# A change to a kernel

A Trainium2 kernel in raw Bass. Each change is traced through the code before it is run; then its result is given, and at the end why.

## The inputs

From the reference program:

~~~python
D_MODEL = 2048
BATCH = 1
SEQ = 512
DEPTH = 1
HEAD_DIM = 64
MIX_WIDTH = D_MODEL
NSA_HEADS = MIX_WIDTH // 2 // HEAD_DIM
NSA_KV_HEADS = NSA_HEADS // 4
NSA_GROUP = NSA_HEADS // NSA_KV_HEADS
SWA_HEADS = (MIX_WIDTH - NSA_HEADS * HEAD_DIM) // HEAD_DIM
SWA_KV_HEADS = SWA_HEADS // 8
SWA_GROUP = SWA_HEADS // SWA_KV_HEADS
CMP_LEN = 32
CMP_STRIDE = 16
CMP_HIDDEN = 4 * HEAD_DIM
SEL_BLOCK = 64
N_SEL = 16
NSA_WINDOW = 512
SWA_WINDOW = 128
NUM_BUCKETS = 32
REL_MAX_DISTANCE = 1024
N_BIAS_HEADS = NSA_HEADS + SWA_HEADS
D_FF = -(-8 * D_MODEL // (3 * 256)) * 256
QBLOCK = 128
RMS_EPS = 1e-5
NEG_INF = -1e30
FORCE_SCORE = 1e6
SPLIT_SIZES = (
    NSA_HEADS * HEAD_DIM,
    NSA_KV_HEADS * HEAD_DIM, NSA_KV_HEADS * HEAD_DIM,
    NSA_KV_HEADS * HEAD_DIM, NSA_KV_HEADS * HEAD_DIM,
    NSA_KV_HEADS * HEAD_DIM, NSA_KV_HEADS * HEAD_DIM,
    NSA_HEADS * 3,
    SWA_HEADS * HEAD_DIM,
    SWA_KV_HEADS * HEAD_DIM, SWA_KV_HEADS * HEAD_DIM,
)
def setup_inputs(seed: int = 0) -> dict:
    key = jax.random.key(seed)
    ks = jax.random.split(key, 18)
    f32 = jnp.float32
    nrm = lambda k, shape, s: jax.random.normal(k, shape, f32) * s
    return {
        "x": nrm(ks[0], (BATCH, SEQ, D_MODEL), 1.0),
        "rel_bias": nrm(ks[1], (NUM_BUCKETS, N_BIAS_HEADS), 0.5),
        "norm_mix": 1.0 + nrm(ks[2], (DEPTH, D_MODEL), 0.02),
        "norm_ffn": 1.0 + nrm(ks[3], (DEPTH, D_MODEL), 0.02),
        "w_in": nrm(ks[4], (DEPTH, D_MODEL, PROJ_WIDTH), D_MODEL ** -0.5),
        "b_in": nrm(ks[5], (DEPTH, PROJ_WIDTH), 0.02),
        "cmp_pos_k": nrm(ks[6], (DEPTH, CMP_LEN, HEAD_DIM), 0.1),
        "cmp_pos_v": nrm(ks[7], (DEPTH, CMP_LEN, HEAD_DIM), 0.1),
        "cmp_k_w1": nrm(ks[8], (DEPTH, CMP_LEN * HEAD_DIM, CMP_HIDDEN), (CMP_LEN * HEAD_DIM) ** -0.5),
        "cmp_k_w2": nrm(ks[9], (DEPTH, CMP_HIDDEN, HEAD_DIM), CMP_HIDDEN ** -0.5),
        "cmp_v_w1": nrm(ks[10], (DEPTH, CMP_LEN * HEAD_DIM, CMP_HIDDEN), (CMP_LEN * HEAD_DIM) ** -0.5),
        "cmp_v_w2": nrm(ks[11], (DEPTH, CMP_HIDDEN, HEAD_DIM), CMP_HIDDEN ** -0.5),
        "sinks": nrm(ks[12], (DEPTH, SWA_HEADS), 1.0),
        "w_out": nrm(ks[13], (DEPTH, MIX_WIDTH, D_MODEL), MIX_WIDTH ** -0.5),
        "w_gate": nrm(ks[14], (DEPTH, D_MODEL, D_FF), D_MODEL ** -0.5),
        "w_up": nrm(ks[15], (DEPTH, D_MODEL, D_FF), D_MODEL ** -0.5),
        "w_down": nrm(ks[16], (DEPTH, D_FF, D_MODEL), D_FF ** -0.5),
        "norm_final": 1.0 + nrm(ks[17], (D_MODEL,), 0.02),
    }
def setup_inputs(seed=0):
    import zlib
    import numpy as np
    out = dict(_drawn_inputs(seed))
    spreads = {}
    factors = {'norm_mix': 8.0,
     'norm_ffn': 4.053,
     'b_in': 2.941,
     'cmp_pos_k': 8.0,
     'sinks': 28.849,
     'norm_final': 8.004,
     'cmp_pos_v': 8.0}
    for name, (base, spread) in spreads.items():
        noise = np.random.default_rng([zlib.crc32(name.encode()), seed]).standard_normal(out[name].shape)
        drawn = base * np.exp(spread * noise) if base else spread * noise
        out[name] = __import__('jax').numpy.asarray(drawn.astype(out[name].dtype))
    for name, factor in factors.items():
        out[name] = (out[name] * factor).astype(out[name].dtype)
    return out
~~~

## The kernel

This version passes the check below. Parts that the changes do not touch are left out, as marked.

~~~python
import math
from contextlib import ExitStack
import numpy as np
import concourse.bass as bass
from concourse import mybir
F32 = mybir.dt.float32
F32R = mybir.dt.float32r
ALU = mybir.AluOpType
ACT = mybir.ActivationFunctionType
AX = mybir.AxisListType
P = 128
SEQ = 512
D_MODEL = 2048
HEAD_DIM = 64
NSA_HEADS = 16
# ... lines 16 to 29 left out
TT = SEQ // P
# ... lines 31 to 33 left out
UNIT = UNIT_KT * UNIT_COLS
RAW = 4
RING = 2
# ... lines 37 to 70 left out
HALF_TOK = SEQ // 2
HALF_K = D_MODEL // 2
HALF_COLS = UNIT_COLS // 2
HALF_KT = KT // 2
PIECE = 1024
W_RING = 4
# ... lines 77 to 86 left out
PIECE_AT = 48
LO_AT = RING * UNIT + P
# ... lines 89 to 104 left out
def out_arrived(g, role):
    slot = OUT_SLOTS[g][role]
    return sum(16 for past in OUT_SLOTS[:g + 1] for at in past.values() if at == slot)
# ... lines 108 to 121 left out
def arrived(n, role):
    slot = QUAD_SLOT[n][role]
    before = sum(16 for past in OUT_SLOTS for at in past.values() if at == slot)
    return before + sum(32 if DOWN0 <= g < GROUPS else 16
                        for g in range(n + 1) for at in QUAD_SLOT[g].values() if at == slot)
# ... lines 127 to 131 left out
ROUNDS = HEADS // 4
# ... lines 133 to 158 left out
def key_columns(kind, i):
    if kind == "b":
        return (0, [0]) if i == 0 else (P + 2 * P * (i - 1), [i - 1, i])
    return P * i * (i + 1) // 2, list(range(i + 1))
T_BANK = {"n": [(0, 0), (1, 0), (2, 0), (1, 384)], "b": [(0, 0), (0, 256), (1, 0), (1, 256)]}
T_SBUF = {"n": [0, 512, 1024, 896], "b": [0, 256, 512, 768]}
T_COPIES = {"n": [(0, 0, 512), (1, 512, 512), (2, 1024, 256)], "b": [(0, 0, 512), (1, 512, 384)]}
S_BANK = [(2, 0), (2, 256), (1, 0), (0, 0)]
# ... lines 167 to 196 left out
    return [m // MINIS_PER_RUN for m in minis_of(x) if m % MINIS_PER_RUN == MINIS_PER_RUN - 1]
V_B_ITEM = next(x for x, (kind, _) in enumerate(ITEMS)
                if kind == "c" and x >= MINI_STEP[MINIS_PER_RUN - 1])
def split_steps():
    steps = []
    for n, x in enumerate(OUT_AFTER):
        free = MINI_STEP[N_MINI - MINIS_PER_RUN + ITEMS[x][1] // 2 // MINI_KT] + 1
        steps.append(max(x + 4, free, steps[-1] if steps else 0))
        while steps.count(steps[-1]) > 2:
            steps[-1] += 1
    return steps
SPLIT_STEP = split_steps()
def splits_of(x):
    return [n for n, step in enumerate(SPLIT_STEP) if min(step, N_ITEMS + 2) == x]
def run_of(tile):
    return next((n for n, (_, t) in enumerate(MINI_RUNS) if t == tile), None)
def first_queries(r):
    return Q_B + 2 * (r - ROUNDS // 2) if 4 * r >= NSA_HEADS else Q_A + 2 * r
BIAS_W = SEQ + P
def build(nc, x, rel_bias, norm_mix, norm_ffn, w_in, b_in, cmp_pos_k, cmp_pos_v, cmp_k_w1,
          cmp_k_w2, cmp_v_w1, cmp_v_w2, sinks, w_out, w_gate, w_up, w_down, norm_final, out):
    x, out, b_in = x[0], out[0], b_in[0]
    w_in, w_out, w_gate, w_up, w_down = w_in[0], w_out[0], w_gate[0], w_up[0], w_down[0]
    x2_dram = nc.dram_tensor("x2_scratch", [TT, P, D_MODEL], F32).ap()
    h_dram = nc.dram_tensor("h_scratch", [CHUNKS, 7, P, 2, 4, HALF_TOK], F32).ap()
    bias_dram = nc.dram_tensor("bias_scratch", [HEADS, P, BIAS_W], F32)
    with ExitStack() as ctx:
        def sb(name, shape, dt=F32):
            return ctx.enter_context(nc.sbuf_tensor(name, shape, dt))
        def sem(name):
            return ctx.enter_context(nc.semaphore(name))
        ident = sb("ident", [P, P])
        ones = sb("ones", [P, P])
        vecs = sb("vecs", [P, P])
        stats = sb("stats", [P, 4, 3, TT])
        valid = sb("valid", [P, 1])
        squares_by_row = sb("squares_by_row", [P, TT, 4])
        cstats = sb("cstats", [P, 3, 2 * TT])
        sink_sb = sb("sink_sb", [P, 2, SWA_HEADS])
        raw = sb("raw", [P, RAW, UNIT])
        w_all = sb("w_all", [P, 2 * RING * UNIT + 2 * P], F32R)
        with ExitStack() as front:
            def first(name, shape, dt=F32):
                return front.enter_context(nc.sbuf_tensor(name, shape, dt))
            proj_q = first("proj_q", [P, K_S, SEQ])
            work = first("work", [P, 2048])
            act_hi = first("act_hi", [P, KT, SEQ], F32R)
            act_lo = first("act_lo", [P, KT, SEQ], F32R)
            proj_kv = first("proj_kv", [P, PROJ_TILES - K_S, SEQ])
            prob_x = first("prob_x", [P, NSA_COLS])
            mini_raw = first("mini_raw", [P, MINI_RAW, MINI])
            mini_hi = first("mini_hi", [P, MINI_RING, MINI], F32R)
            mini_lo = first("mini_lo", [P, MINI_RING, MINI], F32R)
# ... lines 250 to 255 stand in the diff
        X_AT = {name: PIECE_AT + (8 if name == "T3" else 48) for name in x_names}
        with ExitStack() as plain:
            x_plain = {name: plain.enter_context(nc.sbuf_tensor(
                f"x_plain_{name}", [P, X_SIZE + 128], F32)) for name in x_names}
        xc = {name: sb(f"x_{name}", [P, X_SIZE + 128], F32R) for name in x_names}
        def half_of(buf, name, half, at):
            size = X_SIZE // 2
            return buf[name][:, at + size * half:at + size * (half + 1)]
        w_hi = w_all[:, 0:RING * UNIT].rearrange("p (s c) -> p s c", s=RING)
        w_lo = w_all[:, LO_AT:LO_AT + RING * UNIT].rearrange("p (s c) -> p s c", s=RING)
        banks = [ctx.enter_context(nc.psum_tensor(f"bank{i}", [P, SEQ], F32)) for i in range(8)]
        SETS = [banks[0:4], banks[4:8]]
        def tile_of(t):
            return proj_q[:, t, :] if t < K_S else proj_kv[:, t - K_S, :]
        x_chunk = [proj_kv[:, 4 * s:4 * s + 4, :] for s in range(2)]
        x_stage = [proj_kv[:, 8 + s, :] for s in range(X_RING)]
        bias_rows = prob_x[0:HEADS, :]
        rel_rows = proj_q[0:HEADS, 9, 0:NUM_BUCKETS]
        rel_t = proj_q[0:HEADS, 9, 128:128 + NUM_BUCKETS]
        vec_rows = proj_q[:, 10, 0:P]
        w2k = proj_q[:, Q_A + 7, 0:4 * HEAD_DIM].rearrange("p (k r d) -> p k r d", k=2, r=2)
        w2v = proj_q[:, Q_A + 7, 4 * HEAD_DIM:6 * HEAD_DIM].rearrange("p (k d) -> p k d", k=2)
        square = [work[:, 0:512], work[:, 512:1024]]
        in_square = square + [proj_kv[:, 12 + s, :] for s in range(2)]
        sumsq = work[:, 1024:1536]
        rstd = work[:, 1536:2048]
        raw_flat = raw[:, :, :].rearrange("p a b -> p (a b)")
        w1 = [proj_q[:, 8 * s:8 * s + 8, :].rearrange("p a (j m) -> p (a j) m", m=CMP_HIDDEN)
              for s in range(2)]
        ROWS_C = NSA_KV * N_CMP
        blocks = [x_chunk[s].rearrange("p a b -> p (a b)")[:, 0:16 * ROWS_C].rearrange(
            "p (j h n) -> p j h n", j=16, h=NSA_KV) for s in range(2)]
        hidden = [tile_of(K_C + s)[0:ROWS_C, 0:CMP_HIDDEN] for s in range(2)]
        hid_k = tile_of(K_C)[:, 256:256 + 2 * ROWS_C].rearrange("p (k n) -> p k n", k=2)
        hid_v = proj_kv[:, V_C - K_S:V_C - K_S + 2, :].rearrange(
            "p k (h r c) -> p k h r c", h=NSA_KV, r=4)
        vc_pad = work[:, 0:NSA_KV * 4 * HEAD_DIM].rearrange("p (k h d) -> p k h d", k=NSA_KV, h=4)
        pT = [raw_flat[:, NSA_COLS * s:NSA_COLS * (s + 1)] for s in range(4)]
        tables = raw_flat[:, 5120:7168].rearrange("p (s c) -> p s c", s=4)
        pcT = raw_flat[:, 7168:7680]
        prob_c = raw_flat[:, 7680:8192].rearrange("p (i h c) -> p i h c", i=TT, h=4)
        prob_flat = proj_kv[:, K_C - K_S:PROJ_TILES - K_S, :].rearrange("p a b -> p (a b)")
        prob = [prob_flat[:, NSA_COLS * s:NSA_COLS * (s + 1)] for s in range(2)] + [prob_x[:, :]]
        pT_b = [raw_flat[:, 3 * UNIT * (s // 2) + 896 * (s % 2):][:, 0:896] for s in range(4)]
        tables_b = w_lo[:, 0, 1024:2048].bitcast(F32).rearrange("p (s c) -> p s c", s=4)
        score_c = work[:, 1024:1280].rearrange("p (i h c) -> p i h c", i=TT, h=2)
        x2 = proj_q[:, :, :].rearrange("p (i q) c -> p i (q c)", i=TT)
        x2_last = half_of(x_plain, "T1", 0, 0).rearrange("p (i h c) -> p i h c", i=TT, h=2)
        row_junk = work[:, 1536:2048].rearrange("p (h c) -> p h c", h=2)
        def x2_part(tok, half, g):
            at = HALF_K * half + HALF_COLS * g
            return x2[:, 2 * tok:2 * tok + 2, at:at + HALF_COLS]
        def x2_done(tok, half, g):
# ... lines 309 to 335 left out
        def a_tile(name, low, k, i):
            if name[0] == "S":
                return s_split(name, low)[:, k, P * i:P * (i + 1)]
            kh, at = int(name[2]) - 1, HALF_TOK * (int(name[1]) - 1) + P * i
            return (act_lo if low else act_hi)[:, HALF_KT * kh + k, at:at + P]
# ... lines 341 to 348 left out
        def piece_hi(p):
            at = PIECE_AT + (2048, 3072, 0, 1024)[p % W_RING]
            return w_all[:, at:at + PIECE]
        def piece_lo(p):
            at = LO_AT + PIECE_AT + (2048, 3072, 0, 1024)[p % W_RING]
            return w_all[:, at:at + PIECE]
# ... lines 355 to 386 left out
        def sums(name, half):
            at = PIECE_AT if name == "T2" else 0
            return half_of(x_plain, name, half, at).rearrange("p (q i c) -> p q i c", q=2, i=2)
# ... lines 390 to 454 left out
        masked = sem("masked")
# ... lines 456 to 508 left out
        rest_in = {name: sem(f"rest_in_{name}") for name in ("first", "others")}
# ... lines 510 to 536 left out
        def stack_sources(r):
# ... lines 538 to 547 left out
            kv = (r - ROUNDS // 2) // 2 if group_b else r
            f = 64 * (kv % 2)
            for n, t in enumerate([K_B] if group_b else [K_S + kv // 2, K_W + kv // 2]):
# ... lines 551 to 572 left out
        def rows(w, r0, kt, c0, cols):
            return w[bass.ds(r0, kt * P), bass.ds(c0, cols)].rearrange("(t p) c -> p t c", p=P)
        block = ctx.enter_context(nc.Block())
        @block.sync
        def _(sp):
# ... lines 578 to 611 left out
            sp.dma_start(sink_sb[:, 0, :], bass.AP(sinks.tensor, sinks.offset,
# ... lines 613 to 626 left out
            for step in range(8, N_IN):
# ... lines 628 to 635 left out
                if step < 16:
                    for c in (2 * COPIES * (step - 8), 2 * COPIES * (step - 8) + COPIES):
                        for h0, off in ((0, 0), (NSA_HEADS, BIAS_W)):
                            src = bias_rows[h0:h0 + NSA_HEADS, off:off + BIAS_W]
                            sp.dma_start(bias_dram.ap()[h0:h0 + NSA_HEADS, c:c + COPIES, :],
                                         bass.AP(src.tensor, src.offset,
                                                 [list(src.ap[0]), [0, COPIES], [1, BIAS_W]]))\
# ... lines 643 to 659 left out
            def load_table(h):
                if h % NSA_HEADS >= 4:
                    sp.wait_ge(masked, 4 * (last_item(h - 4) + 1))
                first = 0 if h < NSA_HEADS else 2 * P
                sp.dma_start((tables if h < NSA_HEADS else tables_b)[:, h % 4, :],
                             bass.AP(bias_dram, h * P * BIAS_W + P - 1 + first,
# ... lines 666 to 690 left out
            def load_rows(g):
                if g:
                    sp.wait_ge(y_in, 32 * g)
                for half in range(2):
                    at = HALF_K * half + HALF_COLS * g
                    sp.dma_start(x2[:, :, at:at + HALF_COLS],
                                 x[:, at:at + HALF_COLS].rearrange("(i p) c -> p i c", p=P))\
# ... lines 698 to 728 left out
            def save_x2(g):
                sp.wait_ge(tile_added, 4 * (g + 1))
                for half in range(2):
                    at = HALF_K * half + HALF_COLS * g
                    src = x2[:, :, at:at + HALF_COLS] if g < OUT_GROUPS - 1 else x2_last[:, :, half, :]
                    sp.dma_start(x2_dram[:, :, at:at + HALF_COLS].rearrange("i p c -> p i c"), src)\
# ... lines 735 to 854 left out
            sp.dma_start(g_final, bass.AP(norm_final.tensor, norm_final.offset,
# ... lines 856 to 864 left out
        def _(pool):
# ... lines 866 to 891 left out
            for block in range(FF_BLOCKS):
                up_times_gate(block, c22_made, 1, 1)
                up_times_gate(block, c12_made, 0, 1)
                if block < LAST_BLOCK:
# ... lines 896 to 898 left out
                    h_add(block, 0, (1, 1), (0, 1), (1, 1), ALU.add)
                    h_add(block, 1, (0, 1), (0, 0), (0, 1), ALU.subtract)
                    h_add(block, 2, (0, 0), (1, 1), (0, 0), ALU.subtract)
                up_times_gate(block, c21_made, 1, 0)
                if block < LAST_BLOCK:
                    pool.wait_ge(h_made, 3 * block + 3)
                    pool.wait_ge(h_lo_done, 7 * block + 6)
                    h_add(block, 3, (1, 0), (1, 0), (0, 0), ALU.subtract)
# ... lines 907 to 914 left out
        def _(act):
# ... lines 916 to 928 left out
            def input_tile(k):
                ps = SETS[1][k % 4]
# ... lines 931 to 933 left out
                nc.scalar.activation(act_hi[:, k, :], ps[:, :], ACT.Copy,
                                     scale=g_mix[:, k:k + 1])
                nc.scalar.activation(x_stage[k % X_RING], ps[:, :], ACT.Copy).then_inc(x_staged, 1)
# ... lines 937 to 1010 left out
            def exps(x):
                kind, h = ITEMS[x]
                if kind == "c":
                    act.wait_ge(masked, 4 * x + 4)
                    p = prob_c[:, :, h % 4:h % 4 + 2, :]
# ... lines 1016 to 1018 left out
                for i in range(TT):
                    act.wait_ge(masked, 4 * x + i + 1)
# ... lines 1021 to 1327 left out
        def _(dve):
            chain = [0]
            def then(ins):
                chain[0] += 1
                ins.then_inc(dve_chain, 1)
                dve.wait_ge(dve_chain, chain[0])
            def split_lo(step, i=0, per=0):
# ... lines 1335 to 1337 left out
                nc.vector.tensor_tensor(w_lo[:, step % RING, 0:n], raw[:, step % RAW, 0:n],
                                        w_hi[:, step % RING, 0:n].bitcast(F32), ALU.subtract)\
                  .then_inc(lo_done, 1)
            def add_square(k, n):
# ... lines 1342 to 1345 left out
                else:
                    dve.wait_ge(square_added, n)
                    nc.vector.tensor_tensor(sumsq, sumsq, sq, ALU.add).then_inc(square_added, 1)
            def first_split_lo(t):
# ... lines 1350 to 1354 left out
                nc.vector.tensor_tensor(w_lo[:, 0, cols], raw[:, 0, cols],
                                        w_hi[:, 0, cols].bitcast(F32), ALU.subtract)\
                  .then_inc(first_lo if t < UNIT_KT - 1 else lo_done, 1)
            def input_tile(k):
                dve.wait_ge(x_staged, k + 1)
                nc.vector.scalar_tensor_tensor(act_lo[:, k, :], SETS[1][k % 4][:, :],
                                               g_mix[:, k:k + 1], act_hi[:, k, :].bitcast(F32),
                                               ALU.mult, ALU.subtract).then_inc(act_lo_done, 1)
            def newton(mean, root_of, y, t, made=None, count=1):
                then(nc.vector.reciprocal(y, root_of))
                then(nc.vector.tensor_tensor(t, y, y, ALU.mult))
                then(nc.vector.tensor_tensor(t, t, mean, ALU.mult))
                then(nc.vector.tensor_scalar(t, t, -0.5, 1.5, ALU.mult, ALU.add))
                if made is None:
                    then(nc.vector.tensor_tensor(y, y, t, ALU.mult))
# ... lines 1370 to 1372 left out
            def mean_square(bank, n):
                dve.wait_ge(sum_ready, n)
                dve.wait_ge(square_added, KT * n)
                nc.vector.tensor_scalar(sumsq, bank[:, :], 1.0 / D_MODEL, RMS_EPS, ALU.mult, ALU.add)\
# ... lines 1377 to 1388 left out
            def mini_lo_of(m):
                dve.wait_ge(mini_hi_done, m + 1)
                nc.vector.tensor_tensor(mini_lo[:, m % MINI_RING, :], mini_raw[:, m % MINI_RAW, :],
                                        mini_hi[:, m % MINI_RING, :].bitcast(F32), ALU.subtract)\
# ... lines 1393 to 1399 left out
            nc.vector.memset(kc_hi[:, :, :].bitcast(F32), 0.0).then_inc(ones_made, 1)
            nc.vector.memset(kc_lo[:, :, :].bitcast(F32), 0.0).then_inc(ones_made, 1)
# ... lines 1402 to 1424 left out
            then(nc.vector.memset(bias_rows[:, 0:2 * BIAS_W], MASKED))
# ... lines 1426 to 1430 left out
            for b, d0, d1 in runs:
                n = d1 - d0 + 1
                last = nc.vector.tensor_copy(bias_rows[:, SEQ - 1 - d1:SEQ - d0],
                                             rel_t[:, b:b + 1].to_broadcast([HEADS, n]))
            last.then_inc(bias_built, 1)
            for b, d0, d1 in runs:
                d1 = min(d1, SWA_WINDOW - 1)
                if d0 <= d1:
                    n = d1 - d0 + 1
                    last = nc.vector.tensor_copy(
                        bias_rows[:, BIAS_W + SEQ - 1 - d1:BIAS_W + SEQ - d0],
                        rel_t[:, b:b + 1].to_broadcast([HEADS, n]))
# ... lines 1443 to 1446 left out
            def make_blocks(s):
                for t in range(2):
                    for half in range(2):
                        src = tile_of((K_C, V_C)[s] + t)[64 * half:64 * half + 64, :]
                        for lp in range(2):
                            for jj in range(2):
                                v = src[:, CMP_STRIDE * jj + lp:]
                                v = bass.AP(src.tensor, v.offset,
                                            [list(src.ap[0]), [2, 8], [CMP_STRIDE, N_CMP]])
                                pv = pos[s][64 * half:64 * half + 64, :]
                                pv = bass.AP(pv.tensor, pv.offset + CMP_STRIDE * jj + lp,
                                             [list(pv.ap[0]), [2, 8], [0, N_CMP]])
                                last = nc.vector.tensor_tensor(
                                    blocks[s][64 * lp:64 * lp + 64, 8 * jj:8 * jj + 8, 2 * t + half, :],
                                    v, pv, ALU.add)
                last.then_inc(blocks_made, 1)
            def prepare(step):
# ... lines 1464 to 1466 left out
                elif step == 10:
                    then(nc.vector.memset(hid_v, 0.0))
                    then(nc.vector.memset(vc_pad, 0.0))
                    then(nc.vector.memset(score_c, MASKED))
# ... lines 1471 to 1474 left out
                elif step == 15:
                    dve.wait_ge(gate_exp, 1)
                    g_rows = tile_of(GATE)[0:N_GATES, :]
                    then(nc.vector.tensor_scalar(g_rows, g_rows, 1.0, None, ALU.add))
                    nc.vector.reciprocal(g_rows, g_rows).then_inc(gate_made, 1)
                elif step == 14:
                    dve.wait_ge(prep_pe, PREP["hidT1"])
                    for k in range(2):
                        for r in range(4):
                            last = nc.vector.tensor_copy(
                                hid_v[:, k, :, r, 0:N_CMP],
                                banks[6][:, ROWS_C * k:ROWS_C * (k + 1)].rearrange(
                                    "p (h n) -> p h n", h=NSA_KV))
                    last.then_inc(hid_copied, 1)
                elif step == 16:
                    dve.wait_ge(prep_pe, PREP["kc"])
                    dve.wait_ge(ones_made, 4)
                    kc_ps = banks[7][:, 0:ROWS_C].rearrange("p (h n) -> p h n", h=NSA_KV)
                    then(nc.vector.tensor_copy(kc_hi[:, :, 0:N_CMP], kc_ps))
                    nc.vector.tensor_tensor(kc_lo[:, :, 0:N_CMP], kc_ps,
                                            kc_hi[:, :, 0:N_CMP].bitcast(F32), ALU.subtract)\
                      .then_inc(kc_made, 1)
                elif step == 17:
                    dve.wait_ge(prep_pe, PREP["gates"])
                    dve.wait_ge(valid_made, 1)
                    then(nc.vector.tensor_copy(gates[:, :, :].rearrange("p i g -> p (i g)"),
                                               banks[5][:, 0:TT * N_GATES]))
                    g_c = gates[:, 0, :].rearrange("p (h b) -> p h b", b=3)[:, :, 0:1]
                    nc.vector.tensor_scalar(g_c, g_c, valid[:, 0:1], None, ALU.mult)\
                      .then_inc(gate_made, 1)
                    dve.wait_ge(prep_pe, PREP["vc"])
                    for h in range(4):
                        last = nc.vector.tensor_copy(
                            vc_pad[32 * h:32 * h + 32, :, h, :],
                            banks[4][32 * h:32 * h + 32, 0:NSA_KV * HEAD_DIM].rearrange(
                                "p (k d) -> p k d", k=NSA_KV))
                    last.then_inc(kc_made, 1)
            def copy_v(n):
                _, t, bank = V_TILES[n]
                dve.wait_ge(prep_pe, PREP[f"v{n}"])
                nc.vector.tensor_copy(tile_of(t), bank[:, :]).then_inc(v_copied, 1)
            def stack_lo_of(r, part=None):
                first, last = stack_part(r, part)
                if PLACE[r] >= 2 and first == 0:
                    dve.wait_ge(scored, 4 * first_item(ORDER[PLACE[r] - 1]))
                for k, (n, src, hi, dst, scale) in enumerate(stack_sources(r)[1]):
                    if not first < n <= last:
                        continue
                    if r == 0 and k in (4, 7):
                        mini_lo_of(MINI_RING + (k > 4))
                    dve.wait_ge(stack_hi, STACK_BEFORE[PLACE[r]] + n)
                    nc.vector.scalar_tensor_tensor(dst, src, scale, hi.bitcast(F32), ALU.mult,
                                                   ALU.subtract).then_inc(stack_lo, 1)
            def mask_scores(x):
                kind, h = ITEMS[x]
                if kind == "c":
                    dve.wait_ge(scored, 4 * x + 4)
                    for o in range(2):
# ... lines 1533 to 1554 stand in the diff
                if kind != "w":
                    dve.wait_ge(table_sem(h), table_count(h))
                if n >= 3:
                    dve.wait_ge(first_transposed, ITEM_OF[n - 3] + 1)
                    if ITEMS[ITEM_OF[n - 3]][0] != "b":
                        dve.wait_ge(third_transposed, THIRD_BEFORE[ITEM_OF[n - 3]] + 1)
                if n >= 4:
                    dve.wait_ge(normed, NORM_BEFORE[ITEM_OF[n - 4]] + TT)
                for i in range(TT):
                    off, keys = key_columns(kind, i)
                    cols = P * len(keys)
                    dve.wait_ge(scored, 4 * x + max(2, i + 1))
                    b, at = S_BANK[i]
                    first = banks[b][:, at:at + cols]
                    init = 3e38
                    tab = tables[:, h % 4, SEQ - cols:SEQ]
                    if kind == "b":
                        init = sink_sb[:, 1, h - NSA_HEADS:h - NSA_HEADS + 1]
                        tab = tables_b[:, h % 4, 2 * P - cols:2 * P]
                    nc.vector.tensor_tensor_reduce(
                        prob[n % 3][:, off:off + cols], first, tab, 1.0, init, ALU.add, ALU.min, stats[:, n % 4, 0, i:i + 1])\
                      .then_inc(masked, 1)
            def normalise(x):
                kind, h = ITEMS[x]
                if kind == "c":
                    p = prob_c[:, :, h % 4:h % 4 + 2, :]
                    dve.wait_ge(exped, EXP_BEFORE[x] + 1)
                    total = cstats[:, 1, :].rearrange("p (i h) -> p i h", i=TT)
                    rec = cstats[:, 2, :].rearrange("p (i h) -> p i h", i=TT)
                    then(nc.vector.tensor_reduce(total, p, AX.X, ALU.add))
                    then(nc.vector.reciprocal(rec, total))
                    g = gates[:, :, 3 * h:3 * h + 6].rearrange("p i (h b) -> p i h b", b=3)[:, :, :, 0]
                    then(nc.vector.tensor_tensor(rec, rec, g, ALU.mult))
                    nc.vector.tensor_tensor(p, p, rec.unsqueeze(3).to_broadcast([P, TT, 2, 32]),
                                            ALU.mult).then_inc(normed, 1)
                    return
                n = HEAD_INDEX[x]
                dve.wait_ge(exped, EXP_BEFORE[x] + (5 if kind == "b" else 4))
                total, rec = stats[:, n % 4, 1, :], stats[:, n % 4, 2, :]
                if kind == "b":
                    then(nc.vector.tensor_tensor(total, total, rec, ALU.add))
                    last = nc.vector.reciprocal(rec, total)
                else:
                    then(nc.vector.reciprocal(rec, total))
                    g = 3 * h + (1 if kind == "s" else 2)
                    last = nc.vector.tensor_tensor(rec, rec, gates[:, :, g], ALU.mult)
                last.then_inc(factor_made, 1)
                dve.wait_ge(factor_made, n + 1)
                for i in range(TT):
                    off, keys = key_columns(kind, i)
                    p = prob[n % 3][:, off:off + P * len(keys)]
                    nc.vector.tensor_scalar(p, p, rec[:, i:i + 1], None, ALU.mult)\
                      .then_inc(normed, 1)
# ... lines 1608 to 1615 left out
            def waiting_lo(n):
                t = ITEMS[OUT_AFTER[n]][1] // 2
                dve.wait_ge(oa_hi, n + 1)
                nc.vector.tensor_tensor(act_lo[:, t, :], proj_q[:, t, :],
                                        act_hi[:, t, :].bitcast(F32), ALU.subtract)\
# ... lines 1621 to 1632 left out
            nc.vector.memset(prob_c, 0.0).then_inc(prep_done, 1)
# ... lines 1634 to 1659 left out
            def s_sum_of(n):
# ... lines 1661 to 1667 left out
                a, b, op = {"S1": (a_rows("A21"), a_rows("A22"), ALU.add),
                            "S2": (s_sum("S1"), a_rows("A11"), ALU.subtract),
                            "S4": (a_rows("A12"), s_sum("S2"), ALU.subtract),
                            "S3": (a_rows("A11"), a_rows("A21"), ALU.subtract)}[S_ORDER[n]]
                nc.vector.tensor_tensor(s_sum(S_ORDER[n]), a, b, op).then_inc(s_made, 1)
            def s_lo_of(n):
# ... lines 1674 to 1676 left out
                nc.vector.tensor_tensor(s_split(S_ORDER[n], 1), s_sum(S_ORDER[n]),
                                        s_split(S_ORDER[n], 0).bitcast(F32), ALU.subtract)\
                  .then_inc(s_lo, 1)
            def out_piece_lo(g, k):
                p, name, part = 14 * (g - 1) + k, OUT_PRODUCTS[k // 2], k % 2
                dve.wait_ge(piece_hi_done, p + 1)
                nc.vector.tensor_tensor(piece_lo(p),
                                        out_quad(g, OUT_QUAD[name])[:, PIECE * part:PIECE * (part + 1)],
                                        piece_hi(p).bitcast(F32), ALU.subtract)\
                  .then_inc(piece_lo_done, 1)
            def out_sum(g, step):
# ... lines 1688 to 1690 left out
                if step == 1:
                    there("B11")
                    there("B12")
                    nc.vector.tensor_tensor(q["B12"], q["B12"], q["B11"], ALU.subtract)\
                      .then_inc(w_sum1, 1)
                elif step == 2:
# ... lines 1697 to 1699 left out
                    nc.vector.tensor_tensor(q["B12"], q["B22"], q["B12"], ALU.subtract)\
                      .then_inc(w_sum2, 1)
                elif step == 3:
                    dve.wait_ge(w_sum2, g)
                    dve.wait_ge(piece_lo_done, out_done(g, "P1"))
                    nc.vector.tensor_tensor(q["B11"], q["B12"], q["B11"], ALU.subtract)\
                      .then_inc(w_sum3, 1)
                else:
                    dve.wait_ge(w_sum3, g)
                    dve.wait_ge(piece_lo_done, out_done(g, "P6"))
                    nc.vector.tensor_tensor(q["B12"], q["B21"], q["B12"], ALU.subtract)\
                      .then_inc(w_sum4, 1)
            def add_bank(dst, a, bank):
                return nc.vector.tensor_tensor(dst, a, out_rows(bank), ALU.add)
            def add_rest(g, n):
# ... lines 1715 to 1721 left out
                nc.vector.tensor_tensor(r, r, out_u, ALU.add).then_inc(rest_added, 1)
# ... lines 1723 to 1741 left out
            def out_c22(g):
# ... lines 1743 to 1746 left out
                then(add_bank(r, r, out_bank(g, "P7")))
# ... lines 1748 to 1791 left out
            def piece_lo_of(n, k):
                p = P0[n] + k
                dve.wait_ge(piece_hi_done, p + 1)
                nc.vector.tensor_tensor(piece_lo(p), piece_raw(n, k), piece_hi(p).bitcast(F32),
                                        ALU.subtract).then_inc(piece_lo_done, 1)
            def row_mean_of(half):
                mean = stats[:, 0, 0, 2 * half:2 * half + 2]
                dve.wait_ge(row_squared, 14 + 2 * half)
                then(nc.vector.tensor_reduce(mean, squares_by_row[:, 2 * half:2 * half + 2, :], AX.X,
                                             ALU.add))
                nc.vector.tensor_scalar(mean, mean, 1.0 / D_MODEL, RMS_EPS, ALU.mult, ALU.add)\
# ... lines 1803 to 1826 left out
            def x_lo_of(name, part):
                cols = slice(PIECE * part, PIECE * (part + 1))
                where = "T2" if name == "B12" else name
                nc.vector.tensor_tensor(x_lo(where)[:, cols], x_full(name)[:, cols],
                                        x_hi(where)[:, cols].bitcast(F32), ALU.subtract)\
# ... lines 1832 to 1842 left out
            def t_sum(n, dst, a, b):
# ... lines 1844 to 1847 left out
                nc.vector.tensor_tensor(x_full(dst), x_full(a), x_full(b), ALU.subtract)\
# ... lines 1849 to 1858 left out
            def u_and_v(n):
# ... lines 1860 to 1862 left out
                nc.vector.tensor_tensor(u_sum[n % 2], u_sum[n % 2], banks[s + 1][:, :], ALU.add)\
# ... lines 1864 to 1867 left out
                nc.vector.tensor_tensor(v_sum, u_sum[n % 2], banks[s + 2][:, :], ALU.add)\
                  .then_inc(v_made, 1)
            def c22(n):
                dve.wait_ge(piece_done, P0[n] + 10)
                dve.wait_ge(v_made, OUT_GROUPS - 1 + n)
                nc.vector.tensor_tensor(gate_or_up(n, 1, 1), v_sum, banks[4 * (n % 2) + 3][:, :],
                                        ALU.add).then_inc(c22_made, 1)
            def c12(n):
                dve.wait_ge(piece_done, P0[n] + 12)
                nc.vector.tensor_tensor(gate_or_up(n, 0, 1), v_sum, banks[4 * (n % 2) + 1][:, :],
                                        ALU.add).then_inc(c12_made, 1)
            def c21(n):
                dve.wait_ge(piece_done, P0[n] + 14)
                nc.vector.tensor_tensor(gate_or_up(n, 1, 0), u_sum[n % 2],
                                        banks[4 * (n % 2) + 3][:, :], ALU.add).then_inc(c21_made, 1)
# ... lines 1883 to 1888 left out
            def h_lo_of(block, j):
                if block == LAST_BLOCK:
                    f, t = ((0, 0), (1, 1), (0, 1), (1, 0))[j]
                    hi = h_last[:, f, t, :, :].rearrange("p a c -> p (a c)")
                    dst = quarters_r[:, f, t, :, :].rearrange("p a c -> p (a c)")
                else:
                    f, t = ((0, 0), (1, 1), (1, 1), (0, 1), (0, 0), (1, 0), (1, 0))[j]
                    hi = h_stage[:, (7 * block + j) % 2, 0, :]
                    dst = h_stage[:, (7 * block + j) % 2, 1, :]
                dve.wait_ge(h_hi_done, 7 * block + j + 1)
                nc.vector.tensor_tensor(dst, quarter(f, t), hi.bitcast(F32), ALU.subtract)\
                  .then_inc(h_lo_done, 1)
            def w_up_sum(n, step):
                if step == 1:
                    for role in ("A21", "A22"):
                        dve.wait_ge(quad_in[QUAD_SLOT[n][role]], arrived(n, role))
                    nc.vector.tensor_tensor(quad(n, "A21"), quad(n, "A21"), quad(n, "A22"), ALU.add)\
                      .then_inc(w_sum1, 1)
                elif step == 2:
                    dve.wait_ge(w_sum1, OUT_GROUPS - 1 + n)
                    dve.wait_ge(piece_lo_done, P0[n] + 2)
                    nc.vector.tensor_tensor(quad(n, "A11"), quad(n, "A21"), quad(n, "A11"),
                                            ALU.subtract).then_inc(w_sum2, 1)
                elif step == 3:
                    dve.wait_ge(w_sum2, OUT_GROUPS - 1 + n)
                    dve.wait_ge(piece_lo_done, P0[n] + 4)
                    nc.vector.tensor_tensor(quad(n, "A21"), quad(n, "A22"), quad(n, "A11"),
                                            ALU.subtract).then_inc(w_sum3, 1)
                else:
                    dve.wait_ge(w_sum3, OUT_GROUPS - 1 + n)
                    dve.wait_ge(piece_lo_done, P0[n] + 8)
                    nc.vector.tensor_tensor(quad(n, "A11"), quad(n, "A12"), quad(n, "A11"),
                                            ALU.subtract).then_inc(w_sum4, 1)
            def w_down_sum(n, step):
                if step == 1:
                    for role in ("B11", "B12"):
                        dve.wait_ge(quad_in[QUAD_SLOT[n][role]], arrived(n, role))
                    nc.vector.tensor_tensor(quad(n, "B12"), quad(n, "B12"), quad(n, "B11"),
                                            ALU.subtract).then_inc(w_sum1, 1)
                elif step == 2:
# ... lines 1929 to 1931 left out
                    nc.vector.tensor_tensor(quad(n, "B12"), quad(n, "B22"), quad(n, "B12"),
                                            ALU.subtract).then_inc(w_sum2, 1)
                elif step == 3:
                    dve.wait_ge(w_sum2, OUT_GROUPS - 1 + n)
                    nc.vector.tensor_tensor(quad(n, "B11"), quad(n, "B12"), quad(n, "B11"),
                                            ALU.subtract).then_inc(w_sum3, 1)
                else:
                    dve.wait_ge(w_sum3, OUT_GROUPS - 1 + n)
                    dve.wait_ge(piece_lo_done, P0[n] + 8)
                    nc.vector.tensor_tensor(quad(n, "B12"), quad(n, "B21"), quad(n, "B12"),
                                            ALU.subtract).then_inc(w_sum4, 1)
# ... lines 1943 to 2001 left out
            def add_product(n, e):
# ... lines 2003 to 2012 left out
                for i in range(2):
                    if chunk == 0 and e < 2:
                        last = nc.vector.tensor_copy(dst[:, q, i, :], banks[first + i][:, :])
                    else:
                        last = nc.vector.tensor_tensor(dst[:, q, i, :], dst[:, q, i, :],
                                                       banks[first + i][:, :], ALU.add)
                last.then_inc(p_added, 1)
            def unit_lo_of(dq):
                dve.wait_ge(unit_hi, dq + 1)
                nc.vector.tensor_tensor(last_lo[dq], slot_flat(QUAD_SLOT[GROUPS][dq]),
                                        last_hi[dq].bitcast(F32), ALU.subtract).then_inc(unit_lo, 1)
            def flat(t):
                return t.rearrange("p q i c -> p (q i c)")
            def add_sums(dst, a):
                nc.vector.tensor_tensor(flat(dst), flat(dst), flat(a), ALU.add).then_inc(parts_made, 1)
# ... lines 2028 to 2065 left out
            def y_of(i, dq):
                dve.wait_ge(rows_done, 4 * i + dq + 1)
                y = y_rows[i // 2][dq % 2][:, dq // 2, i % 2, :]
                nc.vector.tensor_tensor(y, y, last_bank(i, dq)[:, :], ALU.add).then_inc(y_made, 1)
            for i in range(TT):
# ... lines 2071 to 2082 left out
                then(nc.vector.tensor_reduce(mean, squares_by_row[:, i, :], AX.X, ALU.add))
                nc.vector.tensor_scalar(mean, mean, 1.0 / D_MODEL, RMS_EPS, ALU.mult, ALU.add)\
# ... lines 2085 to 2097 left out
        def _(pe):
# ... lines 2099 to 2184 left out
                        pe.wait_ge(biased, tiles_before(3))
                        pe.wait_ge(hid_copied, 2)
                    elif s == 1:
                        pe.wait_ge(kc_made, 1)
                    elif s == 2:
                        pe.wait_ge(kc_made, 2)
                    elif s == 3:
                        pe.wait_ge(gate_made, 2)
                    else:
                        pe.wait_ge(mini_biased, 2)
                    for j in range(TT):
                        last = nc.tensor.transpose(bank[:, P * j:P * (j + 1)],
                                                   tile_of(t)[:, P * j:P * (j + 1)], ident[:, :])
                last.then_inc(prep_pe, 1)
            pe.wait_ge(ident_made, 1)
            pe.wait_ge(norm_in, 16)
            nc.tensor.transpose(banks[0][:, 0:KT], vec_rows[32:32 + KT, :],
                                ident[32:32 + KT, 32:32 + KT]).then_inc(setup_pe, 1)
            transpose_input(0)
            pe.wait_ge(vecs_ready, 1)
            for step in range(3):
                in_unit(step)
            pe.wait_ge(act_lo_done, KT)
            pe.wait_ge(consts_in, 16 * CONSTS)
            nc.tensor.transpose(SETS[1][1][:, 0:P], vec_rows, ident[:, :]).then_inc(setup_pe, 1)
            pe.wait_ge(rel_in, 16 * 2)
            nc.tensor.transpose(SETS[1][2][0:HEADS, 0:NUM_BUCKETS], rel_rows,
                                ident[0:NUM_BUCKETS, 0:NUM_BUCKETS]).then_inc(setup_pe, 1)
            pe.wait_ge(ones_made, 1)
            sum_squares(SETS[1][0], 1)
            in_unit(3)
            pe.wait_ge(vecs_ready, 3)
            pe.wait_ge(rel_read, 1)
            pe.wait_ge(mean_ready, 1)
            for step in range(4, N_IN):
                if step == 8:
                    pe.wait_ge(gelu_done, 1)
                if step == 12:
                    pe.wait_ge(gelu_done, 2)
                in_unit(step)
                for name in PREP_AFTER.get(step, ()):
                    pe.wait_ge(bank_read, tiles_before(IN_UNITS[step][0]))
                    prepare(name)
            def score(x):
                kind, h = ITEMS[x]
                slot = (PLACE[h // 4] + 1) % 2
                if x == first_item(h // 4):
                    pe.wait_ge(stack_lo, STACK_BEFORE[PLACE[h // 4] + 1])
                def queries(head, i):
                    at = SEQ * (head % 4) + P * i
                    return w_hi[:, slot, at:at + P]
                if kind == "c":
                    if x >= 1:
# ... lines 2238 to 2248 stand in the diff
                for i in range(TT):
                    b, to = S_BANK[i]
# ... lines 2251 to 2257 stand in the diff
                    n = 2 * P if kind == "b" else max(2 * P, P * (i + 1))
                    for at in (k_hi + SEQ, k_hi):
                        last = nc.tensor.matmul(banks[b][:, to:to + n], queries(h, i),
                                                w_lo[:, slot, at + k0:at + k0 + n],
                                                start=at != k_hi, stop=at == k_hi)
                    last.then_inc(scored, 1)
            def transpose_first(x):
                kind, h = ITEMS[x]
                pe.wait_ge(copied, COPY_BEFORE[x])
                if THIRD_BEFORE[x]:
                    pe.wait_ge(third_copied, THIRD_BEFORE[x])
                if x > V_B_ITEM:
                    pe.wait_ge(v_copied, 5)
                if kind == "c":
                    pe.wait_ge(normed, NORM_BEFORE[x] + 1)
                    for i in range(TT):
                        last = nc.tensor.transpose(
                            banks[T_AT[0]][:, P * i:P * (i + 1)],
                            prob_c[:, i, :, :].rearrange("p h c -> p (h c)"), ident[:, :])
                    last.then_inc(first_transposed, 1)
                    return
                n = HEAD_INDEX[x]
                where = T_BANK["b" if kind == "b" else "n"]
                for i in range(TT):
                    pe.wait_ge(normed, NORM_BEFORE[x] + i + 1)
                    off, keys = key_columns(kind, i)
                    for m, j in enumerate(keys):
                        b, col = where[j]
                        col += P * (i - j)
                        if b < 2:
                            last = nc.tensor.transpose(banks[T_AT[b]][:, col:col + P],
                                                       prob[n % 3][:, off + P * m:off + P * (m + 1)],
                                                       ident[:, :])
                last.then_inc(first_transposed, 1)
            def transpose_third(x):
                n = HEAD_INDEX[x]
                pe.wait_ge(copied, COPY_BEFORE[x] + 1)
                for i in (2, 3):
                    off, _ = key_columns("s", i)
                    last = nc.tensor.transpose(banks[T_AT[2]][:, P * (i - 2):P * (i - 1)],
                                               prob[n % 3][:, off + 2 * P:off + 3 * P], ident[:, :])
                last.then_inc(third_transposed, 1)
            def products(x):
                kind, h = ITEMS[x]
                h -= h % 2
                pe.wait_ge(copied, COPY_BEFORE[x + 1])
                if THIRD_BEFORE[x + 1]:
                    pe.wait_ge(third_copied, THIRD_BEFORE[x + 1])
                if kind in "cb":
                    pe.wait_ge(o_hi, sum(y < x for y in OUT_AFTER))
                if kind == "c":
                    for e in range(2):
                        last = nc.tensor.matmul(banks[O_AT][64 * e:64 * e + 64, :],
# ... lines 2311 to 2315 left out
                kv = (h - NSA_HEADS) // 8 if kind == "b" else h // 4
                v = tile_of({"s": V_S, "w": V_W, "b": V_B}[kind] + (0 if kind == "b" else kv // 2))
                for j in range(TT):
                    cols = min(2 * P, SEQ - P * j) if kind == "b" else SEQ - P * j
                    at = T_SBUF["b" if kind == "b" else "n"][j]
                    for e in range(2):
                        slot = (n - 1 + e) % 4
                        vcol = P * j + 64 * (kv % 2)
                        last = nc.tensor.matmul(
                            banks[O_AT][64 * e:64 * e + 64, P * j:P * j + cols],
                            v[:, vcol:vcol + 64], pT_of(x)[slot][:, at:at + cols],
# ... lines 2327 to 2407 left out
            for x in range(N_ITEMS + 3):
# ... lines 2409 to 2418 left out
                if x == N_ITEMS + 1:
                    pe.wait_ge(masked, 4 * N_ITEMS)
# ... lines 2421 to 2424 left out
            def turn(name):
# ... lines 2426 to 2432 left out
                for j in range(4):
# ... lines 2434 to 2436 left out
                    for t in (2 * j, 2 * j + 1):
                        for i in range(2):
                            at = HALF_TOK * (t % 2) + P * i
                            last = nc.tensor.transpose(
                                bank[:, at:at + P],
# ... lines 2442 to 2628 left out
~~~

## The check

Each version is built for the chip and then run in the instruction-level simulator with its race detector on. The run must end, and the outputs must be finite and agree with the reference within bounds. A version can fail by a data race, a semaphore race, a deadlock, NaN or inf, wrong values, a read of memory that it has not written, or a refusal by the build. The simulator fills memory that was never written with NaN and refuses most reads of bytes that still belong to an earlier tile.

## Change 1, to the kernel above

~~~diff
--- before.py
+++ after.py
@@ -250,6 +250,9 @@
             gates = first("gates", [P, TT, N_GATES])
             kc_hi, kc_lo = (w_all[:, at:at + P].rearrange("p (h c) -> p h c", h=NSA_KV)
                             for at in (RING * UNIT, LO_AT + RING * UNIT))
+        def kc_both(kv):
+            hi = kc_hi[:, kv, :]
+            return bass.AP(hi.tensor, hi.offset, [list(hi.ap[0]), [LO_AT, 2], list(hi.ap[1])])
         late = sb("late", [P, K_S * SEQ + 2048], F32R)
         x_names = sorted(X_PLACE, key=X_PLACE.get)
         X_SIZE = 2 * HALF_KT * HALF_TOK
@@ -1533,22 +1536,25 @@
                         dve.wait_ge(table_sem(h + o), table_count(h + o))
                     if PREVIOUS_C[x] is not None:
                         dve.wait_ge(first_transposed, PREVIOUS_C[x] + 1)
-                    ps = banks[0][:, 0:256].rearrange("p (i h c) -> p i h c", i=TT, h=2)
+                    ps = banks[0][:, :].rearrange("p (i h s c) -> p i h s c", i=TT, h=2, s=2)
+                    both = prob_c[:, :, h % 4:h % 4 + 2, :]
                     for i in range(TT):
                         n = 8 * i + 7
                         tab = tables[:, h % 4:h % 4 + 2, :]
                         tab = bass.AP(tab.tensor, tab.offset + SEQ - P - P * i + CMP_LEN - 1,
                                       [list(tab.ap[0]), [SEQ, 2], [CMP_STRIDE, n]])
-                        last = nc.vector.tensor_tensor(score_c[:, i, :, 0:n], ps[:, i, :, 0:n], tab,
-                                                       ALU.add)
-                        if i < TT - 1:
+                        last = nc.vector.tensor_tensor(score_c[:, i, :, 0:n], ps[:, i, :, 0, 0:n],
+                                                       tab, ALU.add)
+                        if i < 2:
                             last.then_inc(masked, 1)
                     then(last)
                     least = cstats[:, 0, :].rearrange("p (i h) -> p i h", i=TT)
-                    then(nc.vector.tensor_reduce(least, score_c, AX.X, ALU.min))
+                    nc.vector.tensor_tensor(both, score_c, ps[:, :, :, 1, :], ALU.add)\
+                      .then_inc(masked, 1)
+                    dve.wait_ge(masked, 4 * x + 3)
+                    then(nc.vector.tensor_reduce(least, both, AX.X, ALU.min))
                     nc.vector.tensor_tensor(
-                        prob_c[:, :, h % 4:h % 4 + 2, :],
-                        least.unsqueeze(3).to_broadcast([P, TT, 2, 32]), score_c, ALU.subtract)\
+                        both, least.unsqueeze(3).to_broadcast([P, TT, 2, 32]), both, ALU.subtract)\
                       .then_inc(masked, 1)
                     return
                 n = HEAD_INDEX[x]
@@ -2238,11 +2244,9 @@
                         pe.wait_ge(masked, 4 * x)
                     for i in range(TT):
                         for e in range(2):
-                            at = 64 * i + 32 * e
-                            nc.tensor.matmul(banks[0][:, at:at + 32], queries(h + e, i),
-                                             kc_lo[:, h // 4, :], start=True, stop=False)
-                            last = nc.tensor.matmul(banks[0][:, at:at + 32], queries(h + e, i),
-                                                    kc_hi[:, h // 4, :], start=False, stop=True)
+                            at = P * i + 64 * e
+                            last = nc.tensor.matmul(banks[0][:, at:at + 64], queries(h + e, i),
+                                                    kc_both(h // 4), start=True, stop=True)
                         last.then_inc(scored, 1)
                     return
                 k_hi = 2 * SEQ if kind == "w" else 0
@@ -2251,7 +2255,7 @@
                     if ITEMS[x - 1][0] != "c":
                         pe.wait_ge(masked, 4 * (x - 1) + max(2, i + 1))
                     elif i == TT - 1:
-                        pe.wait_ge(masked, 4 * x)
+                        pe.wait_ge(masked, 4 * (x - 1) + 3)
                     elif x >= 2:
                         pe.wait_ge(masked, 4 * (x - 2) + max(2, i + 1))
                     k0 = max(0, P * (i - 1)) if kind == "b" else 0
~~~

### Trace

1. Hunks in order.
- Hunk 1 adds `kc_both(kv)`, an access pattern on `w_all` with dims `[partition], [LO_AT, 2], [1, 32]`, starting at `kc_hi[:, kv, :]`.
- Hunk 2 (`mask_scores`, kind "c") views all of `banks[0]` as (i, h, s, c). It names `both` = `prob_c[:, :, h%4:h%4+2, :]`, adds the s=1 half in a new `tensor_tensor` into `both`, moves one `masked` increment from i=2 to that instruction, adds `dve.wait_ge(masked, 4*x+3)`, and runs the reduce and subtract on `both`.
- Hunk 3 (`score`, kind "c") replaces two 32-column matmuls with one 64-column matmul at `at = P*i + 64*e` in `banks[0]`.
- Hunk 4 lowers the wait before the i=3 matmul of the item after a "c" item from `4*x` to `4*(x-1)+3`.

2. `kc_both` addresses. `kc_hi` starts at `RING*UNIT`, `kc_lo` at `LO_AT + RING*UNIT`, so the step `LO_AT` takes s=0 to hi and s=1 to lo, 32 columns each (P / 4). The row of `w_all` is `2*RING*UNIT + 2*P`. The lo block ends at `RING*UNIT + P + RING*UNIT + P`, exactly the row end, so the step stays inside one partition. `raw_flat` is indexed to 8192 with RAW = 4, and `piece_lo` reaches `LO_AT + 48 + 4096`, which points to UNIT = 2048 and `LO_AT` = 4224. The Trainium skill, SBUF — State Buffer, gives a 16-bit step field failing at 32768 elements; 4224 fits. Both blocks are memset whole and then filled in columns `0:N_CMP` at prepare step 16, under the name `w_all`.

3. Matmul output. `at` runs 0, 64 (i=0), 128, 192 (i=1), up to 384, 448 (i=3), ending at column 512: one bank of 512 fp32. The moving operand has 2 × 32 = 64 elements, equal to the output width. The view `(i h s c)` has strides 128, 64, 32, 1, matching `P*i + 64*e + 32*s`. Every matmul has `start=True, stop=True`. The Trainium skill, PSUM — Partial Sum Buffer, states that such a matmul clears written-bits over the bank but not data; nothing accumulates here, so the earlier columns keep their values.

4. Is bank 0 free over columns 256..512 when the "c" matmuls start? `pe.wait_ge(masked, 4*x)` needs all four increments of item x-1, whose i=3 read of `banks[0]` (`S_BANK[3] = (0, 0)`, 512 columns) is the fourth. If x-1 is also "c", its fourth follows its third, the last PSUM reader. The wider write is covered by that wait.

5. `masked` count for a "c" item. Before: i=0,1,2 and the final subtract, four. After: i=0, i=1 give 4x+1, 4x+2; i=2 gives none; i=3 goes through `then(last)` on `dve_chain`; the new add gives 4x+3; the subtract gives 4x+4. Still four per item, all from VectorE, so `act.wait_ge(masked, 4*x+4)`, `load_table`'s `4*(last_item+1)` and `4*N_ITEMS` keep their meaning. `dve.wait_ge(masked, 4*x+3)` waits on the instruction just above it and cannot block.

6. Hunk 4. Item x follows "c" item x-1. Its i=3 matmul writes `banks[0]`. The PSUM readers of item x-1 are four adds and the new add, which posts `4*(x-1)+3`. The new add issues after `then(last)` waited for the i=3 add, the same chain that already carried `score_c` rows 0..2 to the old reduce. The reduce and subtract read only `both` and `least` in SBUF. Value `4*(x-1)+3` therefore marks the last read of bank 0. For x=1 the wait is 3, met by the new add of item 0. The i<3 matmuls use banks 2, 2, 1, which the "c" item never reads; their wait `4*(x-2)+max(2,i+1)` is still produced without help from item x.

7. Values. Before: `score_c = (q·lo + q·hi) + tab`. After: `both = (q·hi + tab) + q·lo`, the same sum up to rounding. Columns n..31, with n = 7, 15, 23, 31, keep `MASKED` from the memset at prepare step 10, since `score_c` is written only at `0:n`. Adding the finite q·lo term, a small residual, leaves them masked; column 31 adds q·0. All PSUM columns read were written in step 3. `least - both` in place is an elementwise op with identical input and output patterns.

8. Legality of the new add. Inputs: `score_c` in SBUF [128, 4, 2, 32], `ps[:, :, :, 1, :]` in PSUM [128, 4, 2, 32]; one PSUM input only, three free dims. Output fp32 in SBUF. `ps[:, i, :, 0, 0:n]` is [128, 2, n], as `tab`.

9. The write to `prob_c` now comes earlier: before the reduce instead of after it. Who last touched these bytes? TensorE's `transpose_first` of the previous "c" item reads all of `prob_c`; `dve.wait_ge(first_transposed, PREVIOUS_C[x]+1)` stands above the new add and closes it. That transpose waited on `normed`, which followed `exped`, so the previous normalise and exps are complete too. For the first "c" item the prior writer is `memset(prob_c, 0.0).then_inc(prep_done, 1)` on VectorE. Any wait on `prep_done` lies in lines left out. In the printed lines, `then(last)` is a completed wait on a later VectorE instruction and stands between that memset and the new add. The old subtract had two such waits ahead of it; the new add has one of the same kind.

10. Same-engine neighbours. The Trainium skill, VectorE: DVE Perf Modes, warns that a read directly after a write on this engine needs a semaphore. New add reads `score_c`: preceded by `then(last)`. Reduce reads `both`: preceded by `wait_ge(masked, 4x+3)`. Subtract reads `least` and `both`: preceded by `then(reduce)`. The next "c" item overwrites `score_c` after the `first_transposed` wait, which follows `masked` 4x+4 through exps and normalise. `least` is covered by the same wait.

11. Waits removed with the old lines: `then` on the old reduce is kept on the new reduce; the two-matmul block held only `scored`, still posted once per i, four per item. `dve.wait_ge(scored, 4*x+4)` sits on the last matmul.

12. Weighing. No fault follows from the printed lines: counts balance, layouts match, values agree. The riskiest new access is the i=3 matmul of the following item into `banks[0]` under the lowered wait; it is closed by the new add's `.then_inc(masked, 1)` at `4*(x-1)+3`, placed after `then(last)`. A lesser risk is the three-dim float32r moving operand, on which the Trainium skill does not say more than the step limit of step 2. The forecast is a pass.

Verdict before the run: it passes the check (chance of passing: 82 in 100).

### Result

The version passed the check. It also gave the right result on a Trainium2 chip.

## Why change 1 passed

A near version was refused by the build:

~~~text
AssertionError: tensor_tensor: in0 and in1 cannot both be in PSUM; an instruction reads at most one non-scalar input from PSUM (copy one to SBUF first)
  line 2631, in kernel: build(nc, **args)
  line 1330, in build: @block.vector
  line 1648, in _: mask_scores(x)
  line 1541, in mask_scores: nc.vector.tensor_tensor(both, ps[:, :, :, 1, :], ps[:, :, :, 0, :], ALU.add)\
~~~

From that version to this one:

~~~diff
--- before.py
+++ after.py
@@ -1539,7 +1539,4 @@
                     ps = banks[0][:, :].rearrange("p (i h s c) -> p i h s c", i=TT, h=2, s=2)
                     both = prob_c[:, :, h % 4:h % 4 + 2, :]
-                    nc.vector.tensor_tensor(both, ps[:, :, :, 1, :], ps[:, :, :, 0, :], ALU.add)\
-                      .then_inc(masked, 1)
-                    dve.wait_ge(masked, 4 * x + 1)
                     for i in range(TT):
                         n = 8 * i + 7
@@ -1547,14 +1544,16 @@
                         tab = bass.AP(tab.tensor, tab.offset + SEQ - P - P * i + CMP_LEN - 1,
                                       [list(tab.ap[0]), [SEQ, 2], [CMP_STRIDE, n]])
-                        last = nc.vector.tensor_tensor(score_c[:, i, :, 0:n], both[:, i, :, 0:n], tab,
-                                                       ALU.add)
+                        last = nc.vector.tensor_tensor(score_c[:, i, :, 0:n], ps[:, i, :, 0, 0:n],
+                                                       tab, ALU.add)
                         if i < 2:
                             last.then_inc(masked, 1)
                     then(last)
                     least = cstats[:, 0, :].rearrange("p (i h) -> p i h", i=TT)
-                    then(nc.vector.tensor_reduce(least, score_c, AX.X, ALU.min))
+                    nc.vector.tensor_tensor(both, score_c, ps[:, :, :, 1, :], ALU.add)\
+                      .then_inc(masked, 1)
+                    dve.wait_ge(masked, 4 * x + 3)
+                    then(nc.vector.tensor_reduce(least, both, AX.X, ALU.min))
                     nc.vector.tensor_tensor(
-                        prob_c[:, :, h % 4:h % 4 + 2, :],
-                        least.unsqueeze(3).to_broadcast([P, TT, 2, 32]), score_c, ALU.subtract)\
+                        both, least.unsqueeze(3).to_broadcast([P, TT, 2, 32]), both, ALU.subtract)\
                       .then_inc(masked, 1)
                     return
@@ -2257,5 +2256,5 @@
                         pe.wait_ge(masked, 4 * (x - 1) + max(2, i + 1))
                     elif i == TT - 1:
-                        pe.wait_ge(masked, 4 * (x - 1) + 1)
+                        pe.wait_ge(masked, 4 * (x - 1) + 3)
                     elif x >= 2:
                         pe.wait_ge(masked, 4 * (x - 2) + max(2, i + 1))
~~~

The single 64-column matmul leaves q·hi and q·lo side by side in `banks[0]`, so VectorE must now sum the two halves. The deciding rule is in the message: an instruction reads at most one non-scalar input from PSUM. The near version broke it with `tensor_tensor(both, ps[:, :, :, 1, :], ps[:, :, :, 0, :], ALU.add)`. The Trainium skill, PSUM — Partial Sum Buffer, agrees: given two PSUM inputs, trn2 reads the second as zeros without an error. Here that would be the hi half (not run).

This version takes each half with an SBUF partner. The loop adds `tab` to `ps[:, i, :, 0, 0:n]` into `score_c`, and `tensor_tensor(both, score_c, ps[:, :, :, 1, :], ALU.add)` adds the lo half. Masked columns keep `MASKED` from `score_c`.

That order moves the last read of bank 0. The increments of `masked` are i=0, i=1, the new add and the subtract, so the new add posts `4 * x + 3`. `dve.wait_ge(masked, 4 * x + 3)` orders the reduce after it, and `pe.wait_ge(masked, 4 * (x - 1) + 3)` holds the next item's i=3 matmul off bank 0. The near version's `+ 1` fitted its own order; kept here, it would release that matmul after the i=0 add alone (not run).

The trace in hindsight. Step 8 decided legality ("one PSUM input only"), the point the near version failed; steps 5 and 6 closed the bank 0 ordering. Step 4 is false for a "b" item: "512 columns" is 256 there, since `keys` is `[2, 3]` at i=3; the wait still covers it. Step 2 inferred `UNIT` = 2048, and step 7 took column 31 as zero, from constants left out. Step 9 could not see the waits on `prep_done`, which are left out, and rested on `then(last)` for the first "c" item. Step 4 did not treat x = 0, where `if x >= 1` skips the wait. The race-detector pass found no race at either place, and the correct result on the chip settles step 12's doubt about the float32r moving operand.

To carry over. When a PSUM accumulation is replaced by side-by-side matmul outputs summed on VectorE, check that each instruction has at most one tensor input in PSUM. Then recount which semaphore value marks the last read of the bank, and compare it with the wait before the next matmul into that bank.
